# A change to a kernel

A Trainium2 kernel in Tile. Each change is traced through the code before it is run; then its result is given, and at the end why.

## The reference

~~~python
import jax, jax.numpy as jnp
from jax import lax
import numpy as np
D_MODEL = 1024
BATCH = 1
SEQ = 2048
DEPTH = 1
CHUNK = 64
Q_BLOCK = 2 * CHUNK
CONV_WIDTH = 31
D_CONV = D_MODEL // 2
SB_HEADS = 8
SB_HEAD_DIM = 64
D_SB = SB_HEADS * SB_HEAD_DIM
EPS = 1e-6
IN_SIZES = (2 * D_CONV, D_CONV, D_SB, D_SB, D_SB, D_SB, D_MODEL, D_MODEL)
D_IN = sum(IN_SIZES)
IN_SPLITS = tuple(int(i) for i in np.cumsum(IN_SIZES)[:-1])
kernel_name = "hybrid_conformer_conv_stickbreaking_gated"
def rms_norm(x, g):
    xf = x.astype(jnp.float32)
    y = xf * lax.rsqrt(jnp.mean(xf * xf, axis=-1, keepdims=True) + EPS)
    return (y * g.astype(jnp.float32)).astype(x.dtype)
def layer_norm(x, g, b):
    xf = x.astype(jnp.float32)
    mu = jnp.mean(xf, axis=-1, keepdims=True)
    xc = xf - mu
    var = jnp.mean(xc * xc, axis=-1, keepdims=True)
    y = xc * lax.rsqrt(var + EPS) * g.astype(jnp.float32) + b.astype(jnp.float32)
    return y.astype(x.dtype)
def conformer_conv_branch(glu_in, gate, w_dw, b_dw, ln_g, ln_b, w_proj):
    a, b = jnp.split(glu_in, 2, axis=-1)
    u = a * jax.nn.sigmoid(b)
    u = lax.conv_general_dilated(
        u, w_dw[:, None, :].astype(u.dtype), window_strides=(1,),
        padding=[(CONV_WIDTH - 1, 0)],
        dimension_numbers=("NWC", "WIO", "NWC"),
        feature_group_count=D_CONV) + b_dw
    u = layer_norm(u, ln_g, ln_b)
    u = jax.nn.silu(u) * jax.nn.silu(gate)
    return u @ w_proj
def stick_breaking_attention(q, k, v):
    scale = SB_HEAD_DIM ** -0.5
    seq = q.shape[1]
    outs = []
    for start in range(0, seq, Q_BLOCK):
        end = start + Q_BLOCK
        qb = q[:, start:end]
        kb = k[:, :end]
        vb = v[:, :end]
        z = jnp.einsum("bqhd,bkhd->bhqk", qb, kb,
                       preferred_element_type=jnp.float32) * scale
        t_idx = start + jnp.arange(Q_BLOCK)[:, None]
        s_idx = jnp.arange(end)[None, :]
        mask = s_idx < t_idx
        log_beta = jax.nn.log_sigmoid(z)
        log_1m_beta = jnp.where(mask, log_beta - z, 0.0)
        suffix = lax.cumsum(log_1m_beta, axis=3, reverse=True) - log_1m_beta
        weights = jnp.where(mask, jnp.exp(log_beta + suffix), 0.0)
        outs.append(jnp.einsum("bhqk,bkhd->bqhd", weights.astype(v.dtype), vb))
    return jnp.concatenate(outs, axis=1)
def head_rms_norm(x, g):
    xf = x.astype(jnp.float32)
    y = xf * lax.rsqrt(jnp.mean(xf * xf, axis=-1, keepdims=True) + EPS)
    return (y * g.astype(jnp.float32)).astype(x.dtype)
def setup_inputs(seed: int = 0) -> dict:
    key = jax.random.key(seed)
    ks = jax.random.split(key, 16)
    f32 = jnp.float32
    x = jax.random.normal(ks[0], (BATCH, SEQ, D_MODEL), f32)
    c = jax.random.normal(ks[1], (BATCH, D_MODEL), f32)
    w_ada = jax.random.normal(ks[2], (DEPTH, D_MODEL, 3 * D_MODEL), f32) * (0.1 * D_MODEL ** -0.5)
    b_small = 0.02 * jax.random.normal(ks[3], (DEPTH, 3 * D_MODEL), f32)
    b_ada = b_small + jnp.concatenate(
        [jnp.zeros((DEPTH, 2 * D_MODEL), f32), jnp.ones((DEPTH, D_MODEL), f32)], axis=-1)
    norm_g = 1.0 + 0.02 * jax.random.normal(ks[4], (DEPTH, D_MODEL), f32)
    w_in = jax.random.normal(ks[5], (DEPTH, D_MODEL, D_IN), f32) * D_MODEL ** -0.5
    q_gain = 1.0 + 0.02 * jax.random.normal(ks[6], (DEPTH, SB_HEAD_DIM), f32)
    k_gain = 1.0 + 0.02 * jax.random.normal(ks[7], (DEPTH, SB_HEAD_DIM), f32)
    w_dw = jax.random.normal(ks[8], (DEPTH, CONV_WIDTH, D_CONV), f32) * CONV_WIDTH ** -0.5
    b_dw = 0.02 * jax.random.normal(ks[9], (DEPTH, D_CONV), f32)
    ln_g = 1.0 + 0.02 * jax.random.normal(ks[10], (DEPTH, D_CONV), f32)
    ln_b = 0.02 * jax.random.normal(ks[11], (DEPTH, D_CONV), f32)
    w_conv_out = jax.random.normal(ks[12], (DEPTH, D_CONV, D_MODEL), f32) * D_CONV ** -0.5
    w_sb_out = jax.random.normal(ks[13], (DEPTH, D_SB, D_MODEL), f32) * D_SB ** -0.5
    w_out = jax.random.normal(ks[14], (DEPTH, D_MODEL, D_MODEL), f32) * D_MODEL ** -0.5
    return {"x": x, "c": c, "w_ada": w_ada, "b_ada": b_ada, "norm_g": norm_g, "w_in": w_in,
            "q_gain": q_gain, "k_gain": k_gain, "w_dw": w_dw, "b_dw": b_dw, "ln_g": ln_g,
            "ln_b": ln_b, "w_conv_out": w_conv_out, "w_sb_out": w_sb_out, "w_out": w_out}
def reference(x, c, w_ada, b_ada, norm_g, w_in, q_gain, k_gain, w_dw, b_dw, ln_g, ln_b,
              w_conv_out, w_sb_out, w_out):
    bsz, seq, _ = x.shape
    c_act = jax.nn.silu(c)
    for l in range(DEPTH):
        mod = c_act @ w_ada[l] + b_ada[l]
        shift, scale, gate = jnp.split(mod[:, None, :], 3, axis=-1)
        h = rms_norm(x, norm_g[l]) * (1.0 + scale) + shift
        u = h @ w_in[l]
        glu_in, gate_a, q, k, v, gate_b, m_a, m_b = jnp.split(u, IN_SPLITS, axis=-1)
        y_a = conformer_conv_branch(glu_in, gate_a, w_dw[l], b_dw[l], ln_g[l], ln_b[l], w_conv_out[l])
        q = head_rms_norm(q.reshape(bsz, seq, SB_HEADS, SB_HEAD_DIM), q_gain[l])
        k = head_rms_norm(k.reshape(bsz, seq, SB_HEADS, SB_HEAD_DIM), k_gain[l])
        v = v.reshape(bsz, seq, SB_HEADS, SB_HEAD_DIM)
        o = stick_breaking_attention(q, k, v).reshape(bsz, seq, D_SB)
        y_b = (o * jax.nn.silu(gate_b)) @ w_sb_out[l]
        y = jax.nn.sigmoid(m_a) * y_a + jax.nn.sigmoid(m_b) * y_b
        x = x + gate * (y @ w_out[l])
    return x
_drawn_inputs = setup_inputs
def setup_inputs(seed=0):
    import zlib
    import numpy as np
    out = dict(_drawn_inputs(seed))
    spreads = {}
    factors = {'norm_g': 6.537, 'q_gain': 8.0, 'k_gain': 8.0, 'b_dw': 7.866, 'ln_g': 8.0, 'ln_b': 8.0}
    for name, (base, spread) in spreads.items():
        noise = np.random.default_rng([zlib.crc32(name.encode()), seed]).standard_normal(out[name].shape)
        drawn = base * np.exp(spread * noise) if base else spread * noise
        out[name] = __import__('jax').numpy.asarray(drawn.astype(out[name].dtype))
    for name, factor in factors.items():
        out[name] = (out[name] * factor).astype(out[name].dtype)
    return out
~~~

## The kernel

This version passes the check below. Parts that the changes do not touch are left out, as marked.

~~~python
from contextlib import ExitStack
import concourse.bass as bass
import concourse.tile as tile
from concourse import mybir
from concourse.masks import make_identity
from concourse._compat import with_exitstack
F32 = mybir.dt.float32
F32R = mybir.dt.float32r
BF16 = mybir.dt.bfloat16
I32 = mybir.dt.int32
AF = mybir.ActivationFunctionType
ALU = mybir.AluOpType
AX = mybir.AxisListType
PSUM = bass.MemoryType.PSUM
DRAM = bass.MemoryType.DRAM
P = 128
SEQ = 2048
D = 1024
KC = D // P
CH = 512
NCH = SEQ // CH
NTB = SEQ // P
DC = 512
JC = DC // P
CW = 31
NH = 8
HD = 64
EPS = 1e-6
MAGIC = 0x5F3759DF
NXT = 8
NWA = 3
RATE = 4
NP = 3
LATE = 600
B_GLU_A, B_GLU_B, B_GA = 0, 4, 8
B_GB, B_MA, B_MB = 24, 28, 36
def f(ap):
    return ap.bitcast(F32)
@with_exitstack
def trunk_kernel(
# ... lines 41 to 48 left out
    w_in: bass.AP,
    w_qkv: bass.AP,
    q_gain: bass.AP,
    k_gain: bass.AP,
# ... lines 53 to 55 left out
    ln_b: bass.AP,
    w_cs: bass.AP,
    w_out: bass.AP,
    out_t: bass.AP,
):
    nc = tc.nc
    cp = ctx.enter_context(tc.tile_pool(name="cp", bufs=1))
    dp = ctx.enter_context(tc.tile_pool(name="dp", bufs=1, space=DRAM))
    def dram(name, shape, dt):
        return dp.tile(shape, dt, name=name, tag=name)
    def rsqrt(pool, v, n, tag, pool_eng=False):
        y = pool.tile([P, n], F32, tag=tag + "y", name=tag + "y")
        t = pool.tile([P, n], F32, tag=tag + "t", name=tag + "t")
        (nc.gpsimd if pool_eng else nc.vector).tensor_scalar(
            out=y.bitcast(I32), in0=v.bitcast(I32), scalar1=-0.5, scalar2=MAGIC,
            op0=ALU.mult, op1=ALU.add)
        for _ in range(3):
            if pool_eng:
                nc.gpsimd.tensor_tensor(out=t, in0=y, in1=y, op=ALU.mult)
                nc.gpsimd.tensor_tensor(out=t, in0=t, in1=v, op=ALU.mult)
                nc.gpsimd.tensor_scalar(out=t, in0=t, scalar1=-0.5, scalar2=1.5,
                                        op0=ALU.mult, op1=ALU.add)
                nc.gpsimd.tensor_tensor(out=y, in0=t, in1=y, op=ALU.mult)
            else:
                nc.vector.scalar_tensor_tensor(out=t, in0=y, scalar=-0.5, in1=y,
                                               op0=ALU.mult, op1=ALU.mult)
# ... lines 82 to 85 left out
    def split_into(src, hi, lo, lo_eng=None):
        for o in range(0, 1024, CH):
            s = slice(o, o + CH)
            wl = wpa.tile([P, CH], F32, tag="wl", name="wl", bufs=2)
            nc.sync.dma_start(wl, src[:, s])
            nc.scalar.copy(out=hi[:, s], in_=wl)
            (lo_eng or nc.gpsimd).tensor_tensor(out=lo[:, s], in0=wl, in1=f(hi[:, s]),
                                                op=ALU.subtract)
    def load_piece(pool, src):
        hi = pool.tile([P, 1024], F32R, tag="whi", name="whi")
        lo = pool.tile([P, 1024], F32R, tag="wlo", name="wlo")
        split_into(src, hi, lo)
        return hi, lo
    pin = [False]
    def mm(*a, **k):
        i = nc.tensor.matmul(*a, **k)
        if pin[0]:
            tc.keep_in_program_order(i)
    def tr(*a):
        i = nc.tensor.transpose(*a)
        if pin[0]:
            tc.keep_in_program_order(i)
    def mm3(ps, whi, wlo, rhi, rlo, start, stop):
        mm(ps, whi, rhi, start=start, stop=False)
        mm(ps, whi, rlo, start=False, stop=False)
        mm(ps, wlo, rhi, start=False, stop=stop)
    def dense(ps, w, rhs, nk, k0=0):
        whi, wlo = w
        rhi, rlo = rhs
        for kc in range(nk):
            s = slice((k0 + kc) * P, (k0 + kc + 1) * P)
            mm3(ps, whi[:, s], wlo[:, s], rhi[kc], rlo[kc], kc == 0, kc == nk - 1)
    ident = cp.tile([P, P], F32, name="ident")
    make_identity(nc, ident)
    invc = cp.tile([P, 1], F32, name="invc")
    nc.gpsimd.memset(invc, 1.0 / DC)
    kst_d = [[dram(f"kst{h}_{g}", [P, CH], F32) for g in range(NCH)] for h in range(NH)]
    qst_d = [[dram(f"qst{h}_{g}", [P, CH], F32) for g in range(NCH)] for h in range(NH)]
# ... lines 124 to 131 left out
    wpa = ctx.enter_context(tc.tile_pool(name="wpa", bufs=2))
    hst = ExitStack()
    hp = hst.enter_context(tc.tile_pool(name="hp", bufs=1))
    hT_ = {}
    def h_tiles(pool, g):
        hT_[g] = tuple([pool.tile([P, CH], F32R, name=f"h{p}{kc}_{g}") for kc in range(KC)]
                       for p in ("hi", "lo"))
    def hT(g):
        return hT_[g]
    ORDER = list(reversed(range(NCH)))
    for g in ORDER[:3]:
        h_tiles(hp, g)
    with ExitStack() as s1:
        sm = s1.enter_context(tc.tile_pool(name="sm1", reuse_waits="tile", bufs=2,
                                           side="right"))
        def load_const(ap, n, name):
            t = sm.tile([P, n], F32, name=name, bufs=1)
            nc.sync.dma_start(t, ap)
            return t
        npiece = [0]
        def piece(src):
            npiece[0] += 1
            return load_piece(wpb if npiece[0] % 3 == 0 else wpa, src)
        def nat_mm(ps, w2, b, half, i, kc, start, stop):
            rh, rl = hT(b)
            t = slice((2 * half + i) * P, (2 * half + i + 1) * P)
            w = slice((kc % 4) * 256, (kc % 4 + 1) * 256)
            wh, wl = w2[kc // 4][0][:, w], w2[kc // 4][1][:, w]
            mm(ps[:, i, :], rh[kc][:, t], wh, start=start, stop=False)
            mm(ps[:, i, :], rh[kc][:, t], wl, start=False, stop=False)
            mm(ps[:, i, :], rl[kc][:, t], wh, start=False, stop=stop)
        def nat_tile(pd, w2, b, half):
            ps = pd.tile([P, 2, 256], F32, tag="pd", name="pd")
            for i in range(2):
                for kc in range(KC):
                    nat_mm(ps, w2, b, half, i, kc, kc == 0, kc == KC - 1)
            return ps
        sq_ = ExitStack()
        qp = sq_.enter_context(tc.tile_pool(name="qp", reuse_waits="tile", bufs=1, side="right"))
        pd = sq_.enter_context(tc.tile_pool(name="pd1", reuse_waits="tile", bufs=5, space=PSUM))
        pt = sq_.enter_context(tc.tile_pool(name="pt1", reuse_waits="tile", bufs=3, space=PSUM))
        mod = sm.tile([P, 24], F32, name="mod", bufs=1)
        gate = cp.tile([P, KC], F32, name="gate")
        def mod_col(j, ca, wa):
            nc.sync.dma_start(wa, w_ada[j])
            nc.vector.scalar_tensor_tensor(out=wa, in0=wa, scalar=1.0, in1=ca,
                                           op0=ALU.mult, op1=ALU.mult,
                                           accum_out=mod[:, j:j + 1])
        todo = []
        deferred = []
        def tick():
            for d in deferred:
                d[0] -= 1
            while deferred and deferred[0][0] <= 0:
                deferred.pop(0)[1]()
            pump(RATE)
        def pump(n):
            with tc.high_priority(offset=-LATE):
                for _ in range(min(n, len(todo))):
                    todo.pop(0)()
        def qk_group(grp, isk, chunks=ORDER, w2=None, ps0=None, eng=nc.gpsimd, tmp=None):
            w2 = w2 or ps0 or [piece(w_qkv[grp, i]) for i in range(2)]
            h4 = (grp % 2) * 4
            dst = kst_d if isk else qst_d
            for b in chunks:
                ssq = sm.tile([P, 4, 4], F32, tag="ssq", name="ssq")
                qn = qp.tile([P, 4, 4, HD], F32, tag="qn", name="qn", bufs=2)
                for half in range(2):
                    tb = slice(2 * half, 2 * half + 2)
                    ps = ps0[half] if ps0 else nat_tile(pd, w2, b, half)
                    nc.scalar.copy(out=qn[:, tb].rearrange("p t h d -> p t (h d)"), in_=ps)
                    if tmp is not None:
                        sq = tmp.tile([P, 8, HD], F32, tag="sqv", name="sqv", bufs=1)
                        qh = qn[:, tb].rearrange("p t h d -> p (t h) d")
                        nc.vector.tensor_tensor(out=sq, in0=qh, in1=qh, op=ALU.mult)
                        nc.vector.tensor_reduce(
                            out=ssq[:, tb].rearrange("p t h -> p (t h)"), in_=sq, axis=AX.X,
                            op=ALU.add)
                    else:
                        sq = qp.tile([P, HD], F32, tag="sqq", name="sqq", bufs=2)
                        for i in range(2):
                            for h in range(4):
                                nc.scalar.activation(
                                    out=sq, in_=qn[:, 2 * half + i, h, :], func=AF.Square,
                                    accum_out=ssq[:, 2 * half + i, h:h + 1])
                    tick()
                v = sm.tile([P, 16], F32, tag="qv", name="qv")
                eng.tensor_scalar(out=v, in0=ssq.rearrange("p t h -> p (t h)"),
                                        scalar1=1.0 / HD, scalar2=EPS,
                                        op0=ALU.mult, op1=ALU.add)
                r = rsqrt(sm, v, 16, "qr", eng is nc.gpsimd)
                q3 = qn.rearrange("p t h d -> p (t h) d")
                eng.tensor_tensor(out=q3, in0=q3,
                                        in1=r.unsqueeze(2).to_broadcast([P, 16, HD]),
                                        op=ALU.mult)
                for pr in range(2):
                    deferred.append([3 + pr, lambda qn=qn, b=b, pr=pr:
                                     transposed(qn, pr, dst, h4, b, isk)])
        def transposed(qn, pr, dst, h4, b, isk):
            if True:
                ps = pt.tile([P, CH], F32, tag="pt", name="pt")
# ... lines 233 to 236 left out
                hi = cvp.tile([P, CH], F32R, tag="qhi", name="qhi", bufs=1)
                lo = cvp.tile([P, CH], F32R, tag="qlo", name="qlo", bufs=1)
                if isk:
                    nc.scalar.mul(hi, ps, gain)
                    nc.vector.scalar_tensor_tensor(out=lo, in0=ps, scalar=gain, in1=f(hi),
                                                   op0=ALU.mult, op1=ALU.subtract)
                else:
                    nc.scalar.copy(out=hi, in_=ps)
                    nc.vector.tensor_tensor(out=lo, in0=ps, in1=f(hi), op=ALU.subtract)
# ... lines 246 to 250 left out
        a_s = sm.tile([P, KC], F32, name="a_s", bufs=1)
        b_s = sm.tile([P, KC], F32, name="b_s", bufs=1)
        def xn_pair(tb0, pool, bufs, pool_eng=False):
            ss = sm.tile([P, 2], F32, tag="ss", name="ss")
            xs = []
            for i in range(2):
                xt = pool.tile([P, D], F32, tag="xt", name="xt", bufs=bufs)
                nc.sync.dma_start(xt, x_n[(tb0 + i) * P:(tb0 + i + 1) * P, :])
                sq = pool.tile([P, D], BF16, tag="sq", name="sq", bufs=1)
                nc.scalar.activation(out=sq, in_=xt, func=AF.Square, accum_out=ss[:, i:i + 1])
                xs.append(xt)
            nc.vector.tensor_scalar(out=ss, in0=ss, scalar1=1.0 / D, scalar2=EPS,
                                    op0=ALU.mult, op1=ALU.add)
            r = rsqrt(sm, ss, 2, "nx", pool_eng)
            for i in range(2):
                nc.vector.tensor_scalar(out=xs[i], in0=xs[i], scalar1=r[:, i:i + 1],
                                        scalar2=None, op0=ALU.mult)
            return xs
        def x_block(xs, kc):
            n = len(xs) * P
            ps = pt.tile([P, CH], F32, tag="pt", name="pt")
            for i, xt in enumerate(xs):
                tr(ps[:, i * P:(i + 1) * P], xt[:, kc * P:(kc + 1) * P], ident)
            return ps[:, :n]
        def modulate(src, hf, g, o, kc, act, lo_eng):
            t = slice(o, o + src.shape[1])
            hi, lo = (h[kc][:, t] for h in hT(g))
            a_, b_ = a_s[:, kc:kc + 1], b_s[:, kc:kc + 1]
            if act[0]:
                nc.scalar.activation(out=hf, in_=src, func=AF.Identity, scale=a_, bias=b_)
            else:
                nc.vector.tensor_scalar(out=hf, in0=src, scalar1=a_, scalar2=b_,
                                        op0=ALU.mult, op1=ALU.add)
            if act[1]:
                nc.scalar.copy(out=hi, in_=hf)
            else:
                nc.vector.tensor_copy(hi, hf)
            lo_eng.tensor_tensor(out=lo, in0=hf, in1=f(hi), op=ALU.subtract)
        def h_half(g, o, pool, bufs):
            xs = xn_pair(4 * g + o, pool, bufs)
            for kc in range(KC):
                hf = pool.tile([P, CH], F32, tag="hf", name="hf", bufs=4)[:, :2 * P]
                modulate(x_block(xs, kc), hf, g, o * P, kc, (1, 0),
                         nc.vector if kc % 4 == 0 else nc.gpsimd)
        with tc.tile_pool(name="hx", reuse_waits="tile", bufs=1) as hx:
            g0 = ORDER[0]
            w2_q1 = [(hx.tile([P, D], F32R, name=f"w1h{i}"), hx.tile([P, D], F32R, name=f"w1l{i}"))
                     for i in range(2)]
            crow = hx.tile([P, D], F32, tag="wa", name="crow", bufs=NWA)[0:1]
            nc.sync.dma_start(crow, c)
            one = sm.tile([1, 1], F32, name="one", bufs=1)
            nc.gpsimd.memset(one, 1.0)
            ca = hx.tile([P, D], F32, name="ca", bufs=1)
            xs = xn_pair(4 * g0, hx, NXT)
            for o in range(0, D, CH):
                s = slice(o, o + CH)
                ps = pt.tile([P, CH], F32, tag="pt", name="pc")
                mm(ps, one.to_broadcast([1, P]), crow[:, s], start=True, stop=True)
                nc.scalar.activation(out=ca[:, s], in_=ps, func=AF.Sigmoid)
                nc.vector.tensor_tensor(out=ca[:, s], in0=ps, in1=ca[:, s], op=ALU.mult)
            xs += xn_pair(4 * g0 + 2, hx, NXT, True)
            ba = load_const(b_ada, 24, "ba")
            ng = load_const(norm_g, KC, "ng")
            ba1 = sm.tile([P, KC], F32, name="ba1", bufs=1)
# ... lines 315 to 317 left out
            qk_ps = [[pd.tile([P, 2, 256], F32, tag="pd", name="pd") for _ in range(2)]
                     for _ in range(2)]
            for kc in range(KC):
                for j in (8 + kc, kc):
                    mod_col(j, ca, hx.tile([P, D], F32, tag="wa", name="wa", bufs=NWA))
                if kc < 2:
                    w2_q0.append(load_piece(wpa, w_qkv[0, kc]))
                elif kc < 4:
                    split_into(w_qkv[1, kc - 2], *w2_q1[kc - 2])
                nc.vector.tensor_tensor(out=b_s[:, kc:kc + 1], in0=mod[:, kc:kc + 1],
                                        in1=ba[:, kc:kc + 1], op=ALU.add)
                nc.vector.scalar_tensor_tensor(out=a_s[:, kc:kc + 1], in0=mod[:, 8 + kc:9 + kc],
                                               scalar=ba1[:, kc:kc + 1], in1=ng[:, kc:kc + 1],
                                               op0=ALU.add, op1=ALU.mult)
                modulate(x_block(xs, kc), hx.tile([P, CH], F32, tag="hf", name="hf", bufs=4),
                         g0, 0, kc, (1, 1),
                         nc.gpsimd if kc < KC - 1 else nc.vector)
                for half in range(2):
                    for i in range(2):
                        nat_mm(qk_ps[0][half], w2_q0, g0, half, i, kc,
                               kc == 0 and i == 0, kc == KC - 1 and i == 1)
            for kc in range(KC):
                for half in range(2):
                    for i in range(2):
                        nat_mm(qk_ps[1][half], w2_q1, g0, half, i, kc,
                               kc == 0 and i == 0, kc == KC - 1 and i == 1)
            for o in (0, 2):
                h_half(ORDER[1], o, hx, NXT)
            qk_group(0, False, ORDER[:1], ps0=qk_ps[0], eng=nc.vector, tmp=hx)
            qk_group(1, False, ORDER[:1], ps0=qk_ps[1], eng=nc.vector, tmp=hx)
            for o in (0, 2):
                h_half(ORDER[2], o, hx, NXT)
        h0 = hst.enter_context(tc.tile_pool(name="h0", reuse_waits="tile", bufs=1))
        h_tiles(h0, ORDER[3])
        wpb = s1.enter_context(tc.tile_pool(name="wpb", reuse_waits="tile", bufs=1))
        with tc.tile_pool(name="hz", reuse_waits="tile", bufs=1) as hz:
            for o in (0, 2):
                h_half(ORDER[3], o, hz, 4)
            wdw = load_const(w_dw, JC * CW, "wdw")
            bdw = load_const(b_dw, JC, "bdw")
            lng = load_const(ln_g, JC, "lng")
# ... lines 359 to 362 left out
        with tc.tile_pool(name="cvp", reuse_waits="tile", bufs=2, side="right") as cvp:
            HALF = SEQ // 2
            ca = cvp.tile([P, D], F32, name="ca", bufs=1)
            nc.sync.dma_start(ca, c.to_broadcast([P, D]))
            sg = cvp.tile([P, D], F32, tag="accp", name="cs", bufs=1)
            nc.scalar.activation(out=sg, in_=ca, func=AF.Sigmoid)
            nc.vector.tensor_tensor(out=ca, in0=ca, in1=sg, op=ALU.mult)
            def conv_half(j, g, u):
                acc = {}
                w0 = j * CW
                def tap(k):
                    s = CW - 1 - k
                    wk = wdw[:, w0 + k:w0 + k + 1]
                    if k < NP:
                        if k == 0:
                            acc["p"] = cvp.tile([P, HALF], F32, tag="accp", name="accp", bufs=1)
# ... lines 379 to 382 left out
                        for o in range(0, HALF, CH):
                            t = cvp.tile([P, CH], F32, tag="tmp", name="tmp", bufs=1)
                            nc.scalar.mul(t, u[:, s + o:s + o + CH], wk)
                            nc.gpsimd.tensor_tensor(out=acc["p"][:, o:o + CH], in0=t,
                                                    in1=acc["p"][:, o:o + CH], op=ALU.add)
                        return
                    us = u[:, s:s + HALF]
                    if k == NP:
                        acc["v"] = cvp.tile([P, HALF], F32, tag="acc", name="acc")
                        nc.vector.tensor_scalar(out=acc["v"], in0=us, scalar1=wk,
                                                scalar2=None if NP else bdw[:, j:j + 1],
                                                op0=ALU.mult, **({} if NP else {"op1": ALU.add}))
                    else:
                        nc.vector.scalar_tensor_tensor(out=acc["v"], in0=us, scalar=wk,
                                                       in1=acc["v"], op0=ALU.mult, op1=ALU.add)
                def last():
                    if NP:
                        nc.vector.tensor_tensor(out=acc["v"], in0=acc["v"], in1=acc["p"],
                                                op=ALU.add)
                    nc.sync.dma_start(cv_d[j][g], acc["v"])
                ks = []
                a_, b_ = list(range(NP)), list(range(NP, CW))
                while a_ or b_:
                    if a_ and len(a_) * (CW - NP) >= len(b_) * NP:
                        ks.append(a_.pop(0))
                    else:
                        ks.append(b_.pop(0))
                for k in ks:
                    todo.append(lambda k=k: tap(k))
                todo.append(last)
            def glu(j):
                us = {}
                w = piece(w_in[B_GLU_B + j])
                for g in ORDER:
                    hf_, o = g // 2, (g % 2) * CH
                    if hf_ not in us:
                        us[hf_] = cvp.tile([P, HALF + CW - 1], F32, tag="u", name="u", bufs=4)
                    ps = pd.tile([P, CH], F32, tag="pd", name="pd")
# ... lines 421 to 423 left out
                w = piece(w_in[B_GLU_A + j])
                nc.gpsimd.memset(us[1][:, HALF:], 0.0)
                for g in ORDER:
                    hf_, o = g // 2, (g % 2) * CH
                    u = us[hf_][:, o:o + CH]
                    ps = pd.tile([P, CH], F32, tag="pd", name="pd")
# ... lines 430 to 436 left out
            def silu_block(blk, dst, after=None):
                w = piece(w_in[blk])
                for g in range(NCH):
                    ps = pd.tile([P, CH], F32, tag="pd", name="pd")
                    dense(ps, w, hT(g), KC)
                    sg = cvp.tile([P, CH], F32, tag="sg", name="sg", bufs=1)
                    nc.scalar.activation(out=sg, in_=ps, func=AF.Sigmoid)
                    nc.vector.tensor_tensor(out=sg, in0=ps, in1=sg, op=ALU.mult)
                    nc.sync.dma_start(dst[g], sg)
                    tick()
            qk_group(0, False, ORDER[1:], w2_q0, eng=nc.vector)
            pin[0] = True
            glu(0)
            for kc in range(KC):
                todo.insert(2 * kc, lambda kc=kc: mod_col(
                    16 + kc, ca, qp.tile([P, D], F32, tag="qn", name="wa", bufs=2)))
# ... lines 453 to 456 left out
            silu_block(B_GA + 1, ga_d[1])
            qk_group(1, False, ORDER[1:])
            glu(2)
            qk_group(2, True)
            glu(3)
            silu_block(B_GA + 2, ga_d[2])
            qk_group(3, True)
            silu_block(B_GA + 3, ga_d[3])
            silu_block(B_GB, gb_d[0])
# ... lines 466 to 469 left out
        with ExitStack() as sl:
            vp = sl.enter_context(tc.tile_pool(name="vp", reuse_waits="tile", bufs=1,
                                               side="right"))
            lp = sl.enter_context(tc.tile_pool(name="lnp", reuse_waits="tile", bufs=1,
                                               side="right"))
            pd = sl.enter_context(tc.tile_pool(name="pd1b", reuse_waits="tile", bufs=5,
                                               space=PSUM))
            pm = sl.enter_context(tc.tile_pool(name="pm1", reuse_waits="tile", bufs=1,
                                               space=PSUM))
            ones = lp.tile([P, P], F32, name="ones")
            nc.gpsimd.memset(ones, 1.0)
            onesr = lp.tile([P, P], F32R, name="onesr")
            nc.vector.tensor_scalar(out=onesr, in0=ones, scalar1=1.0 / DC, scalar2=None,
                                    op0=ALU.mult)
            def ln_load(g):
                cs = slice((g % 2) * CH, (g % 2 + 1) * CH)
                cv = []
                for j in range(JC):
                    t = lp.tile([P, CH], F32, tag=f"cv{j}", name=f"cv{j}", bufs=2)
                    nc.sync.dma_start(t, cv_d[j][g // 2][:, cs])
                    cv.append(t)
                return cv
            def presum(tiles):
                t1 = lp.tile([P, CH], F32, tag="t1", name="t1")
                t2 = lp.tile([P, CH], F32, tag="t2", name="t2")
                nc.gpsimd.tensor_tensor(out=t1, in0=tiles[0], in1=tiles[1], op=ALU.add)
                nc.vector.tensor_tensor(out=t2, in0=tiles[2], in1=tiles[3], op=ALU.add)
                nc.vector.tensor_tensor(out=t1, in0=t1, in1=t2, op=ALU.add)
                return t1
            def diag(cols):
                dg = lp.tile([P, 4, P], F32, tag="dg", name="dg", bufs=1)
                for i in range(4):
                    nc.vector.tensor_scalar(out=dg[:, i, :], in0=ident, scalar1=cols[:, i:i + 1],
                                            scalar2=None, op0=ALU.mult)
                return dg
            def spread(dg):
                pb_ = pm.tile([P, CH], F32, tag="psb", name="psb")
                for i in range(4):
                    mm(pb_[:, i * P:(i + 1) * P], ones, dg[:, i, :],
                                     start=True, stop=True)
                return pb_
            def mean_in(cv):
                t1 = presum(cv)
                hl = lp.tile([P, 2, CH], F32R, tag="hl", name="hl")
                nc.scalar.copy(out=hl[:, 0, :], in_=t1)
                nc.vector.tensor_tensor(out=hl[:, 1, :], in0=t1, in1=f(hl[:, 0, :]),
                                        op=ALU.subtract)
                return hl
            def ln_all():
# ... lines 519 to 522 left out
                for n_, g in enumerate(ORDER):
                    mub = pm.tile([P, CH], F32, tag="psb", name="mub")
# ... lines 525 to 529 left out
                    for j in range(JC):
                        nc.vector.tensor_tensor(out=cv[j], in0=cv[j], in1=mub, op=ALU.subtract)
                        sq = lp.tile([P, CH], F32, tag=f"sq{j}", name=f"sq{j}")
# ... lines 533 to 538 left out
                    vs = pm.tile([P, 4], F32, tag="pst", name="pst")
                    for i in range(4):
                        mm(vs[:, i:i + 1], t1[:, i * P:(i + 1) * P], invc, start=True, stop=True)
                    va = sm.tile([P, 4], F32, tag="va", name="va")
# ... lines 543 to 549 left out
                    for j in range(JC):
# ... lines 551 to 555 left out
                        gt = lp.tile([P, CH], F32, tag="gt", name="gt")
                        nc.sync.dma_start(gt, ga_d[j][g])
                        sg = lp.tile([P, CH], F32, tag=f"sq{j}", name="lsg")
# ... lines 559 to 567 left out
            def v_group(grp):
                w2 = [piece(w_qkv[grp, i]) for i in range(2)]
                h4 = (grp % 2) * 4
                for b in ORDER:
                    st = vp.tile([P, 4, 4, 2, HD], F32R, tag="st", name="st")
# ... lines 573 to 583 left out
            def gate_b(j):
                w = piece(w_in[B_GB + j])
                for g in ORDER:
                    ps = pd.tile([P, CH], F32, tag="pd", name="pd")
                    dense(ps, w, hT(g), KC)
                    sg = lp.tile([P, CH], F32, tag="vsg", name="vsg", bufs=2)
                    nc.scalar.activation(out=sg, in_=ps, func=AF.Sigmoid)
                    nc.vector.tensor_tensor(out=sg, in0=ps, in1=sg, op=ALU.mult)
                    nc.sync.dma_start(gb_d[j][g], sg)
                    next(ln, None)
# ... lines 594 to 601 left out
    with ExitStack() as s2:
        at = s2.enter_context(tc.tile_pool(name="at", reuse_waits="tile", bufs=1, side="right"))
        pd = s2.enter_context(tc.tile_pool(name="pd2", reuse_waits="tile", bufs=2, space=PSUM))
        pz = s2.enter_context(tc.tile_pool(name="pz", reuse_waits="tile", bufs=2, space=PSUM))
        pw = s2.enter_context(tc.tile_pool(name="pw", reuse_waits="tile", bufs=2, space=PSUM))
        pa = s2.enter_context(tc.tile_pool(name="pa", reuse_waits="tile", bufs=2, space=PSUM))
        sc = []
        for qb in range(4):
            sc.append(at.tile([P, CH + 1], F32, name=f"sc{qb}"))
            nc.vector.memset(sc[qb], 1.0)
        tri = at.tile([P, CH], BF16, name="tri")
        nc.gpsimd.memset(tri, 1.0)
        nc.gpsimd.affine_select(out=tri, in_=tri, pattern=[[-1, CH]], compare_op=ALU.is_ge,
                                fill=0.0, base=0, channel_multiplier=1)
        blocks = []
        for j in range(KC):
            blocks.append((B_MA + j, ma_d[j]))
            blocks.append((B_MB + j, mb_d[j]))
        def filler():
            nxt = load_piece(wpa, w_in[blocks[0][0]])
            for i, (blk, dst) in enumerate(blocks):
                whi, wlo = nxt
                for g in range(NCH):
                    ps = pd.tile([P, CH], F32, tag="pd", name="pd")
                    rhi, rlo = hT(g)
                    for kc in range(KC):
                        s = slice(kc * P, (kc + 1) * P)
                        mm3(ps, whi[:, s], wlo[:, s], rhi[kc], rlo[kc], kc == 0, kc == KC - 1)
                        if kc == KC - 1:
                            sg = at.tile([P, CH], F32, tag="fsg", name="fsg", bufs=2)
                            nc.scalar.activation(out=sg, in_=ps, func=AF.Sigmoid)
                            nc.sync.dma_start(dst[g], sg)
                            if g == 0 and i + 1 < len(blocks):
                                nxt = load_piece(wpa, w_in[blocks[i + 1][0]])
                        yield
        kt, vt = {}, {}
        st = {}
        def z_stage(h, rc, g, qb):
            diag = g == rc
            if qb == 0:
                if rc == 0:
                    kt[g] = at.tile([P, CH], F32R, tag=f"kt{g}", name=f"kt{g}")
                    nc.sync.dma_start(f(kt[g]), kst_d[h][g])
                    vt[g] = at.tile([P, 4, P], F32R, tag=f"vt{g}", name=f"vt{g}")
                    nc.sync.dma_start(f(vt[g]), vst_d[h][g])
                if diag:
                    q1 = at.tile([P, CH], F32R, tag="q1", name="q1", bufs=2)
                    q2 = at.tile([P, CH], F32R, tag="q2", name="q2", bufs=2)
# ... lines 650 to 654 left out
            q1, q2 = s_["q"]
            lo = qb * P if diag else 0
            zlo = min(lo, 256)
            qs = slice(qb * P, (qb + 1) * P)
            z = pz.tile([P, CH], F32, tag="z", name="z")
            mm(z[:, zlo:], q1[:, qs], kt[g][:, zlo:], start=True, stop=False)
            mm(z[:, zlo:], q2[:, qs], kt[g][:, zlo:], start=False, stop=True)
            w = at.tile([P, CH], F32, tag="w", name="w", bufs=7)
            nc.scalar.activation(out=w[:, lo:], in_=z[:, lo:], func=AF.Sigmoid, scale=HD ** -0.5)
            nc.scalar.activation(out=z[:, lo:], in_=z[:, lo:], func=AF.Sigmoid,
                                 scale=-HD ** -0.5)
            s = sc[qb]
            if not diag:
                nc.vector.tensor_copy(s[:, 0:1], s[:, CH:CH + 1])
                nc.vector.tensor_tensor_scan(
                    out=s[:, 1:], data0=z, data1=w, initial=s[:, 0:1],
                    op0=ALU.mult, op1=ALU.bypass)
            else:
                nc.vector.tensor_tensor_scan(
                    out=s[:, lo + 1:], data0=z[:, lo:], data1=tri[:, :CH - lo], initial=1.0,
                    op0=ALU.mult, op1=ALU.max)
            nc.gpsimd.tensor_tensor(out=w[:, lo:], in0=w[:, lo:], in1=s[:, lo:CH], op=ALU.mult)
            if diag:
                nc.gpsimd.affine_select(
                    out=w[:, lo:lo + P], in_=w[:, lo:lo + P], pattern=[[1, P]],
                    compare_op=ALU.is_gt, fill=0.0, base=0, channel_multiplier=-1)
            s_["w"][g, qb] = w
        def av_stage(h, rc, g, kb, v_):
            diag = g == rc
            s_ = st[h, rc]
            if diag and kb == 3:
                s_["av"] = pa.tile([P, CH], F32, tag="av", name="av")
            av = s_["av"]
            n = (kb + 1) * P if diag else CH
            pT = pw.tile([P, CH], F32, tag="pT", name="pT")
            for qb in range(n // P):
                tr(pT[:, qb * P:(qb + 1) * P],
                                    s_["w"][g, qb][:, kb * P:(kb + 1) * P], ident)
            thi = at.tile([P, CH], F32R, tag="thi", name="thi", bufs=2)
            tlo = at.tile([P, CH], F32R, tag="tlo", name="tlo", bufs=2)
            if n == P:
                nc.gpsimd.memset(f(thi[:, P:2 * P]), 0.0)
                nc.gpsimd.memset(f(tlo[:, P:2 * P]), 0.0)
            with tc.high_priority(offset=200):
                nc.scalar.copy(out=thi[:, :n], in_=pT[:, :n])
                nc.vector.tensor_tensor(out=tlo[:, :n], in0=pT[:, :n], in1=f(thi[:, :n]),
                                        op=ALU.subtract)
            return max(n, 2 * P), av, thi, tlo
        def av_mm(h, rc, g, kb, v_, n, av, thi, tlo):
            mm(av[:, :n], v_[:, kb, :], thi[:, :n],
                             start=(g == rc and kb == 3), stop=False)
            mm(av[:, :n], v_[:, kb, :], tlo[:, :n],
                             start=False, stop=(g == NCH - 1 and kb == 0))
            if g == NCH - 1 and kb == 0:
                lo_, hi_ = slice(0, HD), slice(HD, P)
                a, b = (lo_, hi_) if h % 2 == 0 else (hi_, lo_)
                oc = at.tile([P, CH], F32, tag="fsg", name="oc", bufs=2)
                nc.scalar.copy(out=oc[a], in_=av[b])
                nc.vector.tensor_tensor(out=oc[a], in0=av[a], in1=oc[a], op=ALU.add)
                nc.sync.dma_start(o_d[h // 2][rc][a], oc[a])
        wcs, wo = {}, {}
        def resident(pool, src, name):
            hi = pool.tile([P, 1024], F32R, name=name + "h")
            lo = pool.tile([P, 1024], F32R, name=name + "l")
            split_into(src, hi, lo, nc.vector)
            return hi, lo
        def io(name):
            return yp.tile([P, CH], F32, tag="io", name=name, bufs=4)
        def split_z(o, t):
            nc.scalar.copy(out=t[:, 0, :], in_=o)
            nc.vector.tensor_tensor(out=t[:, 1, :], in0=o, in1=f(t[:, 0, :]), op=ALU.subtract)
        def load_za(ch):
            z = []
            for kc in range(JC):
                t = yp.tile([P, 2, CH], F32R, tag=f"za{kc}", name=f"za{kc}")
                o = io("n")
                nc.sync.dma_start(o, za_d[kc][ch])
                split_z(o, t)
                z.append(t)
            return [t[:, 0, :] for t in z], [t[:, 1, :] for t in z]
        def load_zb(ch):
            z = []
            for kc in range(JC):
                t = yp.tile([P, 2, CH], F32R, tag=f"zb{kc}", name=f"zb{kc}")
                o = io("o")
                gb = io("gb")
                nc.sync.dma_start(o, o_d[kc][ch])
                nc.sync.dma_start(gb, gb_d[kc][ch])
                nc.gpsimd.tensor_tensor(out=o, in0=o, in1=gb, op=ALU.mult)
                split_z(o, t)
                z.append(t)
            return [t[:, 0, :] for t in z], [t[:, 1, :] for t in z]
        def y_tiles(ch, za, zb, psum, y):
            for j in range(KC):
                ma = io("ma")
                mb = io("mb")
                nc.sync.dma_start(ma, ma_d[j][ch])
                nc.sync.dma_start(mb, mb_d[j][ch])
                ps = []
                whi, wlo = wcs[j]
                for i, (rhi, rlo) in enumerate((za, zb)):
                    ps.append(psum("p" + "12"[i]))
                    for kc in range(JC):
                        s = slice((i * JC + kc) * P, (i * JC + kc + 1) * P)
                        mm3(ps[i], whi[:, s], wlo[:, s], rhi[kc], rlo[kc], kc == 0,
                            kc == JC - 1)
                        if i == 0 or kc < JC - 1:
                            yield
                nc.vector.tensor_tensor(out=ma, in0=ps[0], in1=ma, op=ALU.mult)
                nc.vector.tensor_tensor(out=mb, in0=ps[1], in1=mb, op=ALU.mult)
                nc.vector.tensor_tensor(out=ma, in0=ma, in1=mb, op=ALU.add)
                hi = yp.tile([P, CH], F32R, tag=f"yh{j}", name=f"yh{j}")
                lo = yp.tile([P, CH], F32R, tag=f"yl{j}", name=f"yl{j}")
                nc.scalar.copy(out=hi, in_=ma)
                nc.vector.tensor_tensor(out=lo, in0=ma, in1=f(hi), op=ALU.subtract)
                y[0].append(hi)
                y[1].append(lo)
                yield
        def out_tile(ch, j, y, psum):
            ts_ = slice(ch * CH, (ch + 1) * CH)
            xt = io("xt")
            nc.sync.dma_start(xt, x_t[j][:, ts_])
            ps = psum("po")
            dense(ps, wo[j], y, KC)
            nc.vector.scalar_tensor_tensor(out=xt, in0=ps, scalar=gate[:, j:j + 1], in1=xt,
                                           op0=ALU.mult, op1=ALU.add)
            nc.sync.dma_start(out_t[j][:, ts_], xt)
        fill = filler()
        units = [(h, rc, g) for h in range(NH) for rc in range(NCH) for g in range(rc, NCH)]
        NF = 2 * KC * NCH * KC
        LAST = 4 * len(units) - 18
        PRE = 14
        LAG = 4
        nf = ny = 0
        prev = held = ygen = wr = yp = None
        y = ([], [])
        psum = lambda n: pd.tile([P, CH], F32, tag="pd", name=n)
        while nf < PRE:
            next(fill)
            nf += 1
        for n_, u in enumerate(units + [None]):
            r = [None] * 4
            p = prev[0] if prev else None
            def T(kb):
                if p:
                    r[kb] = av_stage(*p, kb, prev[1])
            def AV(kb):
                if p:
                    av_mm(*p, kb, prev[1], *r[kb])
            def others(q, half):
                nonlocal nf, ny, ygen, wr, yp
                while nf < min(NF, PRE + (2 * q + half + 1) * (NF - PRE) // (2 * LAST)):
                    next(fill)
                    nf += 1
                if q == LAST - 8 and not half:
                    wcs[0] = load_piece(wpa, w_cs[0])
                if q == LAST and not half:
                    hst.close()
                    wr = s3.enter_context(tc.tile_pool(name="wr", reuse_waits="tile", bufs=1))
                    yp = s3.enter_context(tc.tile_pool(name="yp", reuse_waits="tile", bufs=1))
                    za = load_za(0)
                    zb = load_zb(0)
                    wcs[1] = load_piece(wpa, w_cs[1])
                    for j in range(2, KC):
                        wcs[j] = resident(wr, w_cs[j], f"wc{j}")
                    ygen = y_tiles(0, za, zb, lambda n: psum(n), y)
                if q >= LAST + LAG:
                    next(ygen)
                    ny += 1
            for i in range(4):
                if u is not None:
                    z_stage(*u, i)
                others(4 * n_ + i, 0)
                if i == 0:
                    if held:
                        av_mm(*held)
                elif i == 1:
                    T(3)
                    T(2)
                elif i == 2:
                    AV(3)
                    T(1)
                others(4 * n_ + i, 1)
                if i == 2:
                    AV(2)
                    T(0)
                elif i == 3:
                    AV(1)
                    held = (*p, 0, prev[1], *r[0]) if p else None
            prev = (u, vt[u[2]]) if u is not None else None
        av_mm(*held)
        while ny % 8:
            next(ygen)
            ny += 1
        pin[0] = False
    with s3:
        wor = s3.enter_context(tc.tile_pool(name="wor", reuse_waits="tile", bufs=1, side="right"))
        pd = s3.enter_context(tc.tile_pool(name="pd3", reuse_waits="tile", bufs=2, space=PSUM))
        psum = lambda n: pd.tile([P, CH], F32, tag=n, name=n, bufs=4 if n == "po" else 2)
        for ch in range(NCH):
# ... lines 855 to 862 left out
            for j in range(KC):
                if ch == 0:
                    wo[j] = resident(wr if j == 0 else wor, w_out[j], f"wo{j}")
                out_tile(ch, j, y, psum)
def _layout(i):
    import numpy as np
    A = {k: np.asarray(v) for k, v in i.items()}
# ... lines 870 to 875 left out
    return [
# ... lines 877 to 882 left out
        ("w_in", blk(wi, KC, 44)),
        ("w_qkv", cc(qkv).reshape(6, 2, P, 1024)),
        ("q_gain", np.concatenate([A["q_gain"][0]] * 2)[:, None]),
        ("k_gain", np.concatenate([A["k_gain"][0]] * 2)[:, None]),
# ... lines 887 to 889 left out
        ("ln_b", col(A["ln_b"][0], JC)),
        ("w_cs", blk(np.concatenate([A["w_conv_out"][0], A["w_sb_out"][0]]), KC, KC)),
        ("w_out", blk(A["w_out"][0], KC, KC)),
    ]
def kernel(**inputs):
    import numpy as np
    import concourse.bacc as bacc
    from concourse.bass_utils import run_bass_kernel_spmd
    nc = bacc.Bacc("TRN2", target_bir_lowering=False, num_devices=1)
    arrays, args = {}, []
    for name, a in _layout(inputs):
        arrays[f"in_{name}_dram"] = a
        args.append(nc.dram_tensor(f"in_{name}_dram", a.shape, mybir.dt.from_np(a.dtype),
                                   kind="ExternalInput").ap())
    args.append(nc.dram_tensor("out_0_dram", (KC, P, SEQ), F32, kind="ExternalOutput").ap())
    with tile.TileContext(nc) as tc:
        trunk_kernel(tc, *args)
    r = run_bass_kernel_spmd(nc, [arrays], core_ids=[0])
# ... lines 908 to 910 left out
~~~

## The check

Each version is built for the chip and then run in the instruction-level simulator with its race detector on. The run must end, and the outputs must be finite and agree with the reference within bounds. A version can fail by a data race, a semaphore race, a deadlock, NaN or inf, wrong values, a read of memory that it has not written, or a refusal by the build. The simulator fills memory that was never written with NaN and refuses most reads of bytes that still belong to an earlier tile. Tile gives a tile its slot at its first write; tiles of one tag take their slots in the order in which the code first writes them, while other ready work may be reordered; a deadlock over slots is found when the kernel is built.

## Change 1, to the kernel above

~~~diff
--- before.py
+++ after.py
@@ -695,7 +695,7 @@
             if n == P:
                 nc.gpsimd.memset(f(thi[:, P:2 * P]), 0.0)
                 nc.gpsimd.memset(f(tlo[:, P:2 * P]), 0.0)
-            with tc.high_priority(offset=200):
+            with tc.high_priority(offset=80):
                 nc.scalar.copy(out=thi[:, :n], in_=pT[:, :n])
                 nc.vector.tensor_tensor(out=tlo[:, :n], in0=pT[:, :n], in1=f(thi[:, :n]),
                                         op=ALU.subtract)
@@ -746,6 +746,9 @@
             return [t[:, 0, :] for t in z], [t[:, 1, :] for t in z]
         def y_tiles(ch, za, zb, psum, y):
             for j in range(KC):
+                for i in range(2, min(KC, j + 3)):
+                    if i not in wcs:
+                        wcs[i] = resident(wr, w_cs[i], f"wc{i}")
                 ma = io("ma")
                 mb = io("mb")
                 nc.sync.dma_start(ma, ma_d[j][ch])
@@ -782,9 +785,15 @@
         fill = filler()
         units = [(h, rc, g) for h in range(NH) for rc in range(NCH) for g in range(rc, NCH)]
         NF = 2 * KC * NCH * KC
-        LAST = 4 * len(units) - 18
+        LAST = 4 * len(units) - 26
         PRE = 14
         LAG = 4
+        own = [(1.2 if u[1] == u[2] else 1.7) + (2.2 if p[1] == p[2] else 3.4)
+               for u, p in zip(units, units[:1] + units)]
+        share = [max(own) + 20 - own[q // 4] for q in range(LAST)]
+        due = [PRE]
+        for q in range(2 * LAST):
+            due.append(due[-1] + share[q // 2] * (NF - PRE) / (2 * sum(share)))
         nf = ny = 0
         prev = held = ygen = wr = yp = None
         y = ([], [])
@@ -803,7 +812,7 @@
                     av_mm(*p, kb, prev[1], *r[kb])
             def others(q, half):
                 nonlocal nf, ny, ygen, wr, yp
-                while nf < min(NF, PRE + (2 * q + half + 1) * (NF - PRE) // (2 * LAST)):
+                while nf < (int(due[2 * q + half + 1] + 0.001) if q < LAST else NF):
                     next(fill)
                     nf += 1
                 if q == LAST - 8 and not half:
@@ -815,8 +824,6 @@
                     za = load_za(0)
                     zb = load_zb(0)
                     wcs[1] = load_piece(wpa, w_cs[1])
-                    for j in range(2, KC):
-                        wcs[j] = resident(wr, w_cs[j], f"wc{j}")
                     ygen = y_tiles(0, za, zb, lambda n: psum(n), y)
                 if q >= LAST + LAG:
                     next(ygen)
~~~

### Trace

1. The diff, hunk by hunk.
 - `offset=200` becomes `offset=80` around the `thi`/`tlo` evacuation of `pT` (PSUM pool `pw`, tags `thi`/`tlo`, 2 buffers each).
 - `y_tiles` now makes `wcs[2..7]` itself, through `resident(wr, w_cs[i], ...)` and `split_into` (`wl`, 2 buffers).
 - `LAST` drops by 8; `own`, `share` and `due` are new Python lists.
 - The filler loop takes its quota from `due`.
 - The eager `wcs[2..7]` loop at `q == LAST` is gone.

2. The priority change. `nc.scalar.copy(out=thi[:, :n], in_=pT[:, :n])` and the subtract keep their operands, tags and position in the code. Tiles of one tag are still first written in code order, and Tile derives the semaphores from the accesses. Only the rank among ready instructions moves. This one closes.

3. Lazy `wcs`. Is every `wcs[j]` present when `whi, wlo = wcs[j]` runs? At j=0 the range is 2..2, so `wcs[2]` is made. At j=1 it is 3, and at j=5 it is `range(2, 8)`, which makes 7. At j=6 and j=7 `min(KC, j + 3)` is 8 and nothing is missing. `wcs[0]` comes from `q == LAST - 8` and `wcs[1]` from `q == LAST`, both before the first `next(ygen)`. The name `wr` is the enclosing function's variable, assigned through `nonlocal` at `q == LAST`, before the generator body runs. The tile names `wc{i}h`/`wc{i}l` are distinct in a pool with `bufs=1`, and their total is the same as before. The guard `if i not in wcs` stops a second creation in later chunks.

4. The counts. `units` has 8 heads × (4+3+2+1) = 80 entries, so `4 * len(units)` is 320. `LAST` goes from 302 to 294. The loop runs n_ = 0..80, so q reaches 323. `next(ygen)` starts at 298: 26 quarters × 2 halves = 52 steps, and `while ny % 8` takes it to 56. `y_tiles` yields 4 + 3 + 1 = 8 times per j, 64 in all, so the generator is not exhausted; seven j are finished, and by then all six lazy weights exist. The lines that finish ch 0 (855 to 862) are left out.

5. The filler quota. `NF` = 2·8·4·8 = 512, and the generator yields 16 blocks × 4 × 8 = 512 times. `due` has 2·294+1 = 589 entries; the largest index used is 2·293+2 = 588. `own` has 80 entries and `q // 4` is at most 73. The largest `own` is 1.7+3.4 = 5.1 and the smallest 1.2+2.2 = 3.4, so shares lie between 20 and 21.7 and `due` rises almost evenly to 512. At q = 294, half 0, the loop takes `NF` before the `hst.close()` below it, so all filler matmuls on `hT` are emitted before the h pools close. No index error and no `StopIteration` follow.

6. `wcs[0] = load_piece(wpa, ...)` at q = 286. Could it take a `whi` slot ahead of the filler's last block? The last piece is loaded when block 14 reaches g=0, kc=7, item 14·32+7 = 455. At q = 286 about 8 quarters remain at about 1.7 items each, so nf is about 498. Block 15's piece is already loaded and block 14 is used up. The two `wpa` slots go to `wcs[0]` and then, after block 15, to `wcs[1]`, which is loaded at q = 294 after the filler has ended. No slot cycle appears.

7. What moved with `LAST`: the reads in `load_za(0)` and `load_zb(0)`. Both are plain calls, not generators, so their DMAs are emitted at q = 294 itself. `load_za` reads `za_d[kc][0]`; its writer would be `ln_all`, partly left out, in the earlier pool stage. The later reads `ma_d[j][0]` and `mb_d[j][0]` have all been written by the filler.

8. `load_zb(0)` reads `nc.sync.dma_start(o, o_d[kc][ch])` for kc = 0..3, ch = 0. Who writes those bytes, and at what q? The only printed writer is in `av_mm`: `nc.sync.dma_start(o_d[h // 2][rc][a], oc[a])`, under `if g == NCH - 1 and kb == 0`. For `o_d[3][0]` the writers are heads 6 and 7 with rc = 0, g = 3, kb = 0; head 6 gives partitions 0–63 and head 7, by `(hi_, lo_)`, partitions 64–127.

9. Positions of those units. Head 6 starts at unit 60, so (6,0,3) is unit 63, long finished. Head 7 starts at 70: (7,0,0) to (7,0,3) are units 70 to 73. Unit 73 gets its `z_stage` calls at n_ = 73 (q = 292..295). It becomes `prev` for n_ = 74, where `T(3)`..`T(0)` and `AV(3)`, `AV(2)`, `AV(1)` run (q = 296..299). Its kb = 0 part is stored in `held` at n_ = 74, i = 3, and emitted by `av_mm(*held)` at n_ = 75, i = 0, which is q = 300, after `others(300, 0)`.

10. Comparison. With `LAST` = 302 the read follows the write at q = 300, so Tile sees a read after a write. With `LAST` = 294 the read is emitted at n_ = 73, i = 2, half 0. Unit 73 has had only its `z_stage` for qb 0, 1 and 2 by then, and the store for head 7 is six quarters later in the code. Tile tracks dependencies by the access history in code order, so this pair becomes a write after a read: the store is made to wait for the load, and no schedule lets the load see the value.

11. Does anything else fill `o_d[3][0]` partitions 64–127 earlier? The tile is indexed by head pair and row chunk, and no other printed statement writes `o_d`. Its allocation is among lines 124 to 131, left out; `dram` gives each name its own tag, and no earlier tile's data would stand there. Head 6's store covers only `[a]` = partitions 0–63. The load takes all 128 partitions, so half of it was never written.

12. What follows from the read. `nc.gpsimd.tensor_tensor(out=o, in0=o, in1=gb, op=ALU.mult)` would carry the unwritten bytes, which the simulator holds as NaN, into `zb3` if nothing refused the read. They would then reach every `p2` accumulation of chunk 0, and so `y` and `out_t`. No later line reloads `zb` for chunk 0 in the printed code.

13. Weighing. The quota lists, the lazy weights, the slots and the priority close. The early `load_zb(0)` is certain on every schedule: the load of `o_d[3][0]` precedes head 7's store by construction. It is ordered, so it is not a race, and the added wait forms no cycle because the load needs nothing from unit 73. The forecast is a read of DRAM bytes that were never written. The same fault could be reported as NaN if only the values are inspected.

Verdict before the run: it reads memory that it has not written, or goes out of bounds (chance of passing: 3 in 100).

### Result

The version produced NaN or inf.

~~~text
NonfiniteError: o3_0_295 has 32768 nan elements, 50%
~~~

## Trying a fix

Steps 8 to 11 found it. `o3_0_295` is `o_d[3][0]`; its 32768 NaN elements, 50%, are 64 × 512, head 7's partitions. A repair must emit `load_zb(0)` after that head's store at q = 300, before `y_tiles` starts, keeping the earlier `LAST`.

~~~diff
--- before.py
+++ after.py
@@ -788,5 +788,5 @@
         LAST = 4 * len(units) - 26
         PRE = 14
-        LAG = 4
+        LAG = 7
         own = [(1.2 if u[1] == u[2] else 1.7) + (2.2 if p[1] == p[2] else 3.4)
                for u, p in zip(units, units[:1] + units)]
@@ -796,5 +796,5 @@
             due.append(due[-1] + share[q // 2] * (NF - PRE) / (2 * sum(share)))
         nf = ny = 0
-        prev = held = ygen = wr = yp = None
+        prev = held = ygen = wr = yp = za = None
         y = ([], [])
         psum = lambda n: pd.tile([P, CH], F32, tag="pd", name=n)
@@ -812,5 +812,5 @@
                     av_mm(*p, kb, prev[1], *r[kb])
             def others(q, half):
-                nonlocal nf, ny, ygen, wr, yp
+                nonlocal nf, ny, ygen, wr, yp, za
                 while nf < (int(due[2 * q + half + 1] + 0.001) if q < LAST else NF):
                     next(fill)
@@ -823,7 +823,7 @@
                     yp = s3.enter_context(tc.tile_pool(name="yp", reuse_waits="tile", bufs=1))
                     za = load_za(0)
-                    zb = load_zb(0)
                     wcs[1] = load_piece(wpa, w_cs[1])
-                    ygen = y_tiles(0, za, zb, lambda n: psum(n), y)
+                if q == LAST + LAG - 1 and half:
+                    ygen = y_tiles(0, za, load_zb(0), lambda n: psum(n), y)
                 if q >= LAST + LAG:
                     next(ygen)
~~~

The load now stands at q = 300, half 1, after `av_mm(*held)`, so it waits for both halves of `o_d[3][0]`. The generator starts at 301: 46 steps, rounded to 48 of 64, or six whole j. All `zb` staging precedes `ma` and `mb` in the four `io` slots, as before. Later starts of the lazy weights add no slot user. The remaining risk is a slot or space fault that the NaN hid, which seems small. Chance of passing: 88 in 100.

The patched version passed the check.

The run confirms that loading after head 7's store cures the fault; it was not run on a chip. It keeps `LAST` at 294 but starts `y_tiles` at 301, not 298: six whole j in the attention stage, against change 1's seven and the original's five. By the data alone, "before `y_tiles` starts" above is too strict: `zb` is first read at i = 1, after four yields. No run tried a load between those points, where `ma` and `mb` would already hold two of the `io` slots. No run tested the other hunks alone.

## Why change 1 failed

The deciding rule comes from the code and from Tile's tracking: dependencies follow the traced order, so a store traced after a load waits for that load instead of feeding it. Before the change, `LAST` = 302 protected these lines, since the load was traced after the held `av_mm`. A chip would also be harmed: the program itself orders the load first, so it would take whatever DRAM held (not run).

The trace in hindsight. The forecast was right in cause. Steps 8 to 10 decided it. The check reported the read as NaN, the alternative that step 13 allowed for, rather than as an access fault. Step 11 rested on the left-out allocation of `o_d`, and step 7 on the left-out writer of `za_d`. The patched version keeps the priority change, the filler quota and the lazy weights, and it passed with them. That agrees with their closing in steps 2, 3 and 5, though it starts the generator later, so the counts of step 4 from q = 298 were not run to a passing end.

To carry over. When a change moves a read earlier in an unrolled schedule, recompute where the last producer of each tile that it reads is emitted, including any part held back to a later trip, and check that it still precedes the read.
